# A change to a kernel

A Trainium2 kernel in raw Bass. Each change is traced through the code before it is run; then its result is given, and at the end why.

## The inputs

From the reference program:

~~~python
D_MODEL = 1024
BATCH = 1
SEQ = 512
DEPTH = 2
N_META = 16
N_EVEN = (DEPTH + 1) // 2
N_ODD = DEPTH // 2
LRU_WIDTH = D_MODEL // 2
LRU_HEADS = 4
LRU_HEAD_DIM = LRU_WIDTH // LRU_HEADS
CONV_WIDTH = 4
LRU_C = 8.0
MLA_HEADS = 8
MLA_NOPE = 64
MLA_ROPE = 32
MLA_V = 64
MLA_Q_RANK = D_MODEL // 4
MLA_KV_RANK = D_MODEL // 8
ATTN_BLOCK = 128
EVEN_IN = 2 * LRU_WIDTH + MLA_Q_RANK + MLA_KV_RANK + MLA_ROPE
EVEN_MIX = LRU_WIDTH + MLA_HEADS * MLA_V
RET_HEADS = 4
RET_QK_DIM = D_MODEL // RET_HEADS
RET_V_DIM = 2 * RET_QK_DIM
RET_CHUNK = 128
RET_IN = 2 * RET_HEADS * RET_QK_DIM + 2 * RET_HEADS * RET_V_DIM
RET_MIX = RET_HEADS * RET_V_DIM
D_FF = 4 * D_MODEL
ROPE_BASE = 10000.0
DN_ALPHA = (2 * DEPTH) ** 0.25
DN_BETA = (8 * DEPTH) ** -0.25
EPS = 1e-5
NEG_INF = -1e30
N_MIXERS = 2
N_CONV_LAYERS = (DEPTH + N_MIXERS - 1) // N_MIXERS
N_ATTN_LAYERS = DEPTH // N_MIXERS
CONV_WIDTH_2 = 3
N_HEADS = 16
KV_LATENT = 128
N_IDX_HEADS = 8
IDX_DIM = 64
TOPK_MAX = 256
def setup_inputs(seed=0):
    out = dict(first_inputs(seed))
    for name, value in second_inputs(seed + 1).items():
        if name != "x":
            out[name + "_2"] = value
    return out
def setup_inputs(seed=0):
    import zlib
    import numpy as np
    out = dict(_drawn_inputs(seed))
    spreads = {}
    factors = {'ev_b_rg_a': 8.0,
     'ev_b_rg_x': 8.0,
     'ev_q_norm_g': 8.0,
     'ev_kv_norm_g': 8.0,
     'kv_norm_g_2': 8.0,
     'kidx_ln_g_2': 8.0,
     'kidx_ln_b_2': 8.0,
     'router_bg_2': 8.0,
     'router_be_2': 7.974}
    for name, (base, spread) in spreads.items():
        noise = np.random.default_rng([zlib.crc32(name.encode()), seed]).standard_normal(out[name].shape)
        drawn = base * np.exp(spread * noise) if base else spread * noise
        out[name] = __import__('jax').numpy.asarray(drawn.astype(out[name].dtype))
    for name, factor in factors.items():
        out[name] = (out[name] * factor).astype(out[name].dtype)
    return out
~~~

## The kernel

This version passes the check below. Parts that the changes do not touch are left out, as marked.

~~~python
import math
from contextlib import ExitStack, nullcontext
import numpy as np
import concourse.bass as bass
from concourse import mybir
F = mybir.dt.float32
FR = mybir.dt.float32r
U = mybir.dt.uint32
I = mybir.dt.int32
ALU = mybir.AluOpType
ACT = mybir.ActivationFunctionType
AX = mybir.AxisListType.X
T1 = 528
T2 = 512
# ... lines 15 to 30 left out
class Signal:
# ... lines 32 to 35 left out
    def mark(self, *keys, by=1):
        self.n += by
        for k in keys:
            self.at[k] = self.n
        return self.sem, by
# ... lines 41 to 45 left out
    def __getitem__(self, key):
        return self.sem, self.at.get(key, 0)
# ... lines 48 to 60 left out
class Engine:
# ... lines 62 to 66 left out
    def wait_ge(self, sem, n):
        if not self.real or self.seen.get(sem.name, 0) >= n:
            return
        assert n > 0, sem.name
        self.e.wait_ge(sem, n)
        self.seen[sem.name] = n
# ... lines 73 to 76 left out
    def act(self, o, i, fn, scale=1.0, bias=0.0, acc=None):
        if acc is None:
            return self.e.activation(o, i, fn, bias=bias, scale=scale)
        return self.e.activation(o, i, fn, bias=bias, scale=scale, accum_out=acc)
# ... lines 81 to 86 left out
    def ts(self, o, a, s1, s2, op0, op1=None):
        if op1 is None:
            return self.e.tensor_scalar(o, a, s1, None, op0)
        return self.e.tensor_scalar(o, a, s1, s2, op0, op1)
    def stt(self, o, a, s, b, op0, op1):
        return self.e.scalar_tensor_tensor(out=o, in0=a, scalar=s, in1=b, op0=op0, op1=op1)
# ... lines 93 to 104 left out
class Ring:
    def __init__(self, places, where, emptied):
        self.places = places
        self.holder = [None] * len(places)
        self.n = 0
        self.where = where
        self.emptied = emptied
    def take(self, e, key):
        i = self.n % len(self.places)
        self.n += 1
        if self.holder[i] is not None:
            self.emptied(e, self.holder[i])
        self.holder[i] = key
        self.where[key] = self.places[i]
        return self.places[i]
    def drain(self, e):
        for i, key in enumerate(self.holder):
            if key is not None:
                self.emptied(e, key)
            self.holder[i] = None
def program(nc, A, out):
    ctx = ExitStack()
    with ctx:
# ... lines 128 to 143 left out
        tmpA = sb("tmpA", [128, 6, T1])
# ... lines 145 to 149 left out
        ps = ctx.enter_context(nc.psum_tensor("ps", [128, 4096], F))
# ... lines 151 to 174 left out
        def split(u, T, p0=0, p1=128):
            if T == T1:
                return [(u[p0:p1, 512 * a:512 * a + 264], 264 * a, 264 * a + 264) for a in range(2)]
            return [(u[p0:p1, 0:T2], 0, T2)]
        def whole(u, T, p0=0, p1=128):
            if T == T1:
                return halves(u[p0:p1, :])[:, :, 0:264]
            return u[p0:p1, 0:T2]
# ... lines 183 to 193 left out
        Bd = nc.dram_tensor("bias_rows", (16, 640), F, kind="Internal").ap()
# ... lines 195 to 201 left out
        tb_in = [signal(f"tb{i}_in") for i in range(4)]
# ... lines 203 to 211 left out
        dve_init, dve_lru, dve_ln, dve_soft, dve_rot, dve_ret, dve_rows, dve_dsa, dve_route, dve_moe = (
            signal("dve_" + n) for n in
            ("init", "lru", "ln", "soft", "rot", "ret", "rows", "dsa", "route", "moe"))
        act_lru, act_ln, act_soft, act_ret, act_rows, act_dsa, act_moe = (
            signal("act_" + n) for n in ("lru", "ln", "soft", "ret", "rows", "dsa", "moe"))
        pool_lru, pool_ln, pool_rot, pool_rows, pool_moe = (
# ... lines 218 to 221 left out
        every += [const_in, vrow_in, x_in, rope_in, gate_in, grow_in, rot_in, decay_in, gb_in, bias_in, norm_in,
# ... lines 223 to 225 left out
                  act_dsa, act_moe, pool_lru, pool_ln, pool_rot, pool_rows, pool_moe]
        U_ = {}
        def emptied(e, key):
# ... lines 229 to 233 left out
        C8 = [(256 * i, 256) for i in range(8)]
        CX = [(512, 256), (768, 256), (1024, 256), (1280, 128), (0, 256), (256, 256)]
        CC = [(c + 256 * j, 256) for j in range(4) for c in (1024, 2048, 0)]
        LOADS = []
# ... lines 238 to 251 left out
        def need_mlp(l):
            for hf in range(2):
                need(A["mlp_w1"][l], 0, 8, [(2048 * hf + c, n) for c, n in C8])
# ... lines 255 to 277 left out
        need(W_AT, 0, 8, [(2432, 256)] + C8)
# ... lines 279 to 283 left out
        def load(e, n):
            srcs, _ = LOADS[n]
# ... lines 286 to 317 left out
        def split_lo(e):
            p = e.part
            if p == len(PARTS):
                return
            e.part += 1
            hi, lo = halves_of(p)
            e.wait_ge(*w_hi[p])
            e.tt(lo, part_view(p), hi.bitcast(F), ALU.subtract).then_inc(*w_lo.mark(p))
        def dense(e, stage, cols, K, rhs, T, units):
# ... lines 327 to 330 left out
            def by_upper(p, k, kg, u):
                xh, _, ev, _ = rhs(kg + k)
# ... lines 333 to 336 left out
            def by_lower(p, k, kn, kg, u, key):
                _, xl, _, ev = rhs(kg + k)
# ... lines 339 to 376 left out
        def dense_all(*a):
            for _ in dense(*a):
                pass
# ... lines 380 to 411 left out
        def start_act(e):
            e.wait_ge(*dve_init["vrow"])
            r = 0
            for name, n in VROWS:
                a = A[name]
                a = a if len(a.shape) == 2 else a[0]
                if name == "ev_conv_w" or name == "conv_k_2":
                    src = a.rearrange("w (r c) -> (w r) c", c=128)
                else:
                    src = a.rearrange("l (r c) -> (l r) c", c=128)
                e.dma(vrow[r:r + n, :], src).then_inc(*vrow_in.land("all"))
# ... lines 423 to 425 left out
            for f in range(8):
# ... lines 427 to 432 left out
                emptied(e, ("x", f))
                e.acp(HS[:, 0, f, :], hT[:, f, :]).then_inc(*x_hi.mark(("x", f)))
            e.wait_ge(*dve_emptied["vt"])
        def start_dve(e):
# ... lines 437 to 439 left out
            e.mset(tmpA[:, :, :], 0.0).then_inc(*dve_init.mark("tmp"))
            e.wait_ge(*const_in["all"])
            for f in range(8):
                if f == 5:
                    split_lo(e)
                    split_lo(e)
# ... lines 446 to 478 left out
        S, Q, SQ0, SQ1, MU, RS = (tmpA[:, i, :] for i in range(6))
# ... lines 480 to 499 left out
        def even_pe(e, units):
            units.drain(e)
            main, side = (Ring([PS[i] for i in x], U_, emptied) for x in ((0, 1), (2, 3)))
            for m in dense(e, "win", CX[:4], 8, even_x, T1, main):
# ... lines 504 to 512 left out
            for m in dense(e, "win", CX[4:], 8, even_x, T1, main):
# ... lines 514 to 528 left out
        def rms_act(e, what):
            srcs, n = RMS[what]
            for i, x in enumerate(srcs):
# ... lines 532 to 534 left out
                emptied(e, ("win", (8, 9, 10)[(what == "kv") * 2 + i]))
# ... lines 536 to 538 left out
            e.act(halves(MU), whole(U_["rms", what], T1), ACT.Sqrt, scale=1.0 / n, bias=eps5).then_inc(
                *act_emptied.mark(("rms", what)))
        def even_act(e):
            e.act(sm[:, 12:16], lam, ACT.Abs).then_inc(*act_lru.mark())
            e.wait_ge(*act_lru.now)
            e.act(sm[:, 12:16], sm[:, 12:16], ACT.Exp, scale=-1.0).then_inc(*act_lru.mark())
            e.wait_ge(*act_lru.now)
            e.act(sm[:, 12:16], sm[:, 12:16], ACT.Ln, bias=1.0).then_inc(*act_lru.mark("gam"))
            for m in range(4, 11):
# ... lines 548 to 562 left out
                if m == 10:
                    for c in range(4):
                        e.wait_ge(*dve_lru["d", c])
                        e.act(RG[:, c, :], RG[:, c, :], ACT.Sqrt, scale=-1.0).then_inc(*act_lru.mark(("mult", c)))
# ... lines 567 to 580 left out
        def even_dve(e):
            e.ts(sm[:, 16:20], lam, 0.0, 8.0, ALU.min, ALU.mult).then_inc(*dve_lru.mark())
            e.wait_ge(*act_lru["gam"])
            e.wait_ge(*dve_lru.now)
            e.stt(gam, sm[:, 12:16], -8.0, sm[:, 16:20], ALU.mult, ALU.add).then_inc(*dve_lru.mark("gam"))
            for m in range(4, 11):
                split_lo(e)
# ... lines 588 to 591 left out
                if m < 8:
                    c = m - 4
                    cw = [vec("ev_conv_w", 4 * j + c) for j in range(4)]
                    emptied(e, ("win", m))
                    e.wait_ge(*pool_lru["pad"])
                    e.ts(XC[:, c, :], pR[:, c, 0:T1], cw[0], vec("ev_conv_b", c), ALU.mult, ALU.add).then_inc(
                        *dve_lru.mark())
                    for j in range(1, 4):
                        e.wait_ge(*dve_lru.now)
                        e.stt(XC[:, c, :], pR[:, c, j:j + T1], cw[j], XC[:, c, :], ALU.mult, ALU.add).then_inc(
                            *dve_lru.mark(("conv", c)))
                if 5 <= m < 9:
                    c = m - 5
                    e.wait_ge(*act_emptied["r", c])
                    e.ts(RG[:, c, :], RG[:, c, :], gam[:, c:c + 1], None, ALU.mult).then_inc(*dve_lru.mark(("a", c)))
                if m == 9:
                    for c in range(4):
# ... lines 609 to 613 left out
                        e.stt(RG[:, c, :], XC[:, c, :], 1.0, RG[:, c, :], ALU.add, ALU.mult).then_inc(
# ... lines 615 to 619 left out
            for m in range(4):
                split_lo(e)
                if m == 0:
                    e.wait_ge(*act_emptied["rms", "q"])
                    e.recip(RS, MU).then_inc(*dve_lru.mark())
                    for i in range(2):
                        e.wait_ge(*dve_lru.now)
                        e.stt(pQ[:, i, :], pQ[:, i, :], vec("ev_q_norm_g", i), RS, ALU.mult, ALU.mult).then_inc(
                            *dve_lru.mark(("pQ", i)))
                if m == 1:
# ... lines 630 to 633 left out
                    e.stt(pKV, pKV, vec("ev_kv_norm_g", 0), RS, ALU.mult, ALU.mult).then_inc(*dve_lru.mark("pKV"))
# ... lines 635 to 674 left out
        OT = tmpA[:, 0:5, 0:512]
        rots = (tmpA[0:96, 5, :], P0[0:96, 0, :])
# ... lines 677 to 685 left out
        def mla_pe(e, units):
# ... lines 687 to 711 left out
            kb = Ring([PS[0], PS[1]], U_, emptied)
            tb = Ring([BANK[4], BANK[5]], U_, emptied)
            ob = Ring([BANK[6], BANK[7]], U_, emptied)
            for x in range(-3, 40):
                if x + 3 < 40:
                    h, i, t0, tn, n = qblock(x + 3)
                    u = kb.take(e, ("s", x + 3))
# ... lines 719 to 725 left out
                if 0 <= x + 1 < 40:
                    h, i, t0, tn, n = qblock(x + 1)
                    u = tb.take(e, ("pt", x + 1))
# ... lines 729 to 733 left out
                if x >= 0:
                    h, i, t0, tn, n = qblock(x)
                    if i == 0:
                        u_o = ob.take(e, ("o", h))
# ... lines 738 to 746 left out
                if x > 10 and x % 10 == 1:
                    turn_out_pe(e, kb, x // 10 - 1)
            turn_out_pe(e, kb, 3)
            kb.drain(e)
            tb.drain(e)
            ob.drain(e)
        def turn_out_pe(e, kb, f):
            u = kb.take(e, ("out", f))
# ... lines 755 to 758 left out
            kb.n += 1
        def mla_act(e):
# ... lines 761 to 765 left out
            for x in range(-3, 40):
                if 0 <= x + 2 < 40:
# ... lines 768 to 772 left out
                    e.act(P0[0:tn, (x + 2) % 3, 0:n], U_["s", x + 2][0:tn, 0:n], ACT.Exp, scale=SC96, bias=negm,
# ... lines 774 to 792 left out
        def mla_dve(e):
# ... lines 794 to 809 left out
            for x in range(-3, 40):
                if 0 <= x + 2 < 40:
# ... lines 812 to 819 left out
                    e.ts(negm, negm, -SC96, None, ALU.mult).then_inc(*dve_soft.mark(("max", x + 2)))
# ... lines 821 to 825 left out
                if x >= 0 and x % 5 == 4:
# ... lines 827 to 829 left out
                    for j in range(5):
# ... lines 831 to 833 left out
                        e.ts(OT[0:jn, j, 64 * h:64 * h + 64], u[0:jn, 64 * j:64 * j + 64], sm[0:jn, c:c + 1], None,
# ... lines 835 to 850 left out
        def sum_dve(e, stage, m, alpha):
            x = hT[:, m, :]
            e.wait_ge(*summed[stage, m])
            e.stt(fit(x, T1), fit(x, T1), alpha, whole(U_[stage, m], T1), ALU.mult, ALU.add).then_inc(
# ... lines 855 to 915 left out
        def ln_dve(e, l):
# ... lines 917 to 927 left out
            e.ts(sq, sq, 0.0, 1e-5, ALU.max, ALU.add).then_inc(*dve_ln.mark())
# ... lines 929 to 931 left out
            for i, (t0, tn) in enumerate(TT):
                e.ts(SQ0[:, t0:t0 + tn], ident[:, 128 - tn:128], rs[:, i:i + 1], None, ALU.mult).then_inc(
# ... lines 934 to 940 left out
            for m in range(8):
# ... lines 942 to 946 left out
                e.stt(halves(x), halves(x), vec(g + "_g", 8 * c + m), whole(U_["rs", l], T1), ALU.mult,
# ... lines 948 to 959 left out
        def mlp_pe(e, units, l):
            for hf in range(2):
                dense_all(e, ("w1", l), [(2048 * hf + 256 * i, 256) for i in range(8)], 8, ln_x(2 * l), T1, units)
                dense_all(e, ("w2", l, hf), C4, 16, half_x(l, hf), T1, units)
            ln_pe(e, units, 2 * l + 1)
        def mlp_act(e, l):
            for hf in range(2):
                for m in ups(hf):
# ... lines 968 to 972 left out
                    e.act(halves(x), whole(U_[("w1", l), m], T1), ACT.Relu).then_inc(*act_emptied.mark((("w1", l), m)))
# ... lines 974 to 980 left out
        def out_splits(e, split, m):
            for _ in range(1 if m % 2 else 3):
                split(e)
        def mlp_dve(e, l):
            for hf in range(2):
                for m in ups(hf):
                    i, x = m % 16, (MU, RS)[m % 2]
                    split_lo(e)
# ... lines 989 to 991 left out
                for m in range(8):
                    out_splits(e, split_lo, m)
# ... lines 994 to 1002 left out
        def out0_pe(e, units):
            dense_all(e, ("out", 0), C4, 8, mix0_x, T1, units)
# ... lines 1005 to 1010 left out
        def out0_dve(e):
            for m in range(8):
                split_lo(e)
# ... lines 1014 to 1024 left out
        vT = tmpA[:, 0:4, :]
        ta0, ta1 = tmpA[:, 4, :], tmpA[:, 5, :]
# ... lines 1027 to 1042 left out
        def ret_pe(e, units):
            for h in range(4):
                for n, m in enumerate(dense(e, "od", qk_cols(h), 8, ln_x(1), T1, units)):
                    if n == 2 and h > 0:
                        ret_norm_pe(e, units, h - 1)
                dense_all(e, "od", vg_cols(h), 8, ln_x(1), T1, units)
                for i, (t0, tn) in enumerate(TT):
                    u = units.take(e, ("vt", h, i))
                    for f in range(4):
                        emptied(e, ("od", 16 + 4 * h + f))
# ... lines 1053 to 1063 left out
                for f in range(4):
                    u = units.take(e, ("o", h, f))
                    for i in range(5):
                        emptied(e, ("vt", h, i))
# ... lines 1068 to 1076 left out
            dense_all(e, ("out", 1), C4, 16, mix1_x, T1, units)
# ... lines 1078 to 1087 left out
        def ret_scaled_act(e, h):
            e.wait_ge(*normed["ret", h])
            e.act(halves(ta0), whole(U_["rms", h], T1), ACT.Sqrt, scale=1.0 / 512, bias=eps5).then_inc(
# ... lines 1091 to 1146 left out
        def ret_dve(e):
            for h in range(4):
                for n, m in enumerate(tiles(qk_cols(h))):
                    split_lo(e)
# ... lines 1151 to 1162 left out
                for z in (0, 2):
                    x1, x2 = qk[:, z, :], qk[:, z + 1, :]
                    m = (2 * h if z == 0 else 8 + 2 * h)
                    emptied(e, ("od", m))
# ... lines 1167 to 1169 left out
                    emptied(e, ("od", m + 1))
# ... lines 1171 to 1176 left out
                for m in tiles(vg_cols(h)):
                    split_lo(e)
# ... lines 1179 to 1185 left out
                for j, (j0, jn) in enumerate(TT):
                    e.wait_ge(*scored["ret", h, j])
                    e.wait_ge(*decay_in[h])
                    e.stt(sT[0:jn, j, j0:T1], U_["s", h, j][0:jn, j0:T1], 1.0 / 16.0, Dt[0:jn, 0:T1 - j0], ALU.mult,
# ... lines 1190 to 1200 left out
            for m in range(8):
                out_splits(e, split_lo, m)
# ... lines 1203 to 1239 left out
        def backwards(a):
            (p, _), (_, n) = a.ap
# ... lines 1242 to 1244 left out
        def rows_x(l):
            if l == 0:
                return lambda k: (HS[:, 0, k, 16:T1], HS[:, 1, k, 16:T1], x_hi["ln", 3, k], x_lo_pool["ln", 3, k])
            return lambda k: (HS[:, 0, k, 16:T1], HS[:, 1, k, 16:T1], x_hi["rows", k], x_lo["rows", k])
        def proj_pe(e, units, l, K, rhs):
            def turn(m):
                u = units.take(e, ("turn", l, m))
                emptied(e, (("proj", l), m))
                for t in range(4):
                    q = e.tp(u[:, 128 * t:128 * t + 128], tmpA[:, m % 2, 128 * t:128 * t + 128], ident)
                q.then_inc(*turned.mark(("turn", l, m)))
            for m in dense(e, ("proj", l), C4, K, rhs, T2, units):
# ... lines 1257 to 1259 left out
        def proj_act(e, l, K):
            for m in range(8):
# ... lines 1262 to 1268 left out
                e.acp(tmpA[:, m % 2, 0:512], U_[("proj", l), m][:, 0:512]).then_inc(*act_emptied.mark((("proj", l), m)))
        def proj_dve(e, l, K):
            def add(m):
# ... lines 1272 to 1276 left out
                else:
                    e.wait_ge(*pool_rows["x", 1, 3])
                e.stt(x, x, ALPHA, U_["turn", l, m][:, 0:512].rearrange("p (a b) -> p a b", a=4), ALU.mult,
# ... lines 1280 to 1284 left out
            for m in range(8):
                if K == 16:
                    out_splits(e, split_lo, m)
                else:
                    split_lo(e)
# ... lines 1290 to 1304 left out
        def centre_dve(e, t, key):
# ... lines 1306 to 1309 left out
            if t % 2 == 0:
                e.ts(X[:, t, :], X[:, t, :], mv[:, 0:1], rs, ALU.subtract, ALU.mult).then_inc(
                    *dve_rows.mark(("centred", key, t)))
            else:
                e.stt(mv[:, 0:1], mv[:, 0:1], -1.0, rs, ALU.mult, ALU.mult).then_inc(*dve_rows.mark(("shift", key, t)))
        def centre_act(e, t, key):
            st, mv, rs = stats(t)
            if t % 2:
                e.wait_ge(*dve_rows["shift", key, t])
                e.act(X[:, t, :], X[:, t, :], ACT.Identity, scale=rs, bias=mv[:, 0:1]).then_inc(
# ... lines 1320 to 1336 left out
        def turn_act(e, key, parts):
            for f in range(1, 8, 2):
                g, b = factors(key, f)
                e.wait_ge(*turned["x", key, 3, f])
                e.act(xT(f), turn_bank(key, f), ACT.Identity, scale=g, bias=b).then_inc(
                    *act_emptied.mark(("bank", key, f // 2), ("xT", key, f)))
            if parts:
                for f in range(8):
                    emptied(e, ("xT", key, f))
                    e.acp(HS[:, 0, f, 16:T1], xT(f)).then_inc(*x_hi.mark(("rows", f)))
        def turn_dve(e, key, parts):
            for f in range(0, 8, 2):
                g, b = factors(key, f)
                e.wait_ge(*turned["x", key, 3, f])
                e.ts(xT(f), turn_bank(key, f), g, b, ALU.mult, ALU.add).then_inc(
# ... lines 1352 to 1357 left out
        def turn_pool(e, key):
# ... lines 1359 to 1361 left out
            for t in range(4):
# ... lines 1363 to 1365 left out
                e.tt(x, x, GB[:, 0, :], ALU.mult).then_inc(*pool_rows.mark())
                e.wait_ge(*pool_rows.now)
                e.tt(x, x, GB[:, 1, :], ALU.add).then_inc(*pool_rows.mark(("x",) + (KEYN[key],) + (t,)))
# ... lines 1369 to 1392 left out
        def bias_row():
            return tmpA[:, 0, 288:360]
        def finish_sp(e, l):
# ... lines 1396 to 1401 left out
            else:
                load_gb(e, (1, 0), pool_rows["x", 1, 3])
# ... lines 1404 to 1408 left out
        def conv_pe(e, units):
            dense_all(e, "conv", CC, 8, rows_x(0), T2, units)
# ... lines 1411 to 1417 left out
                        q = e.tp(u[:, 128 * f:128 * f + 128], hT[:, 4 * hf + f, 16 + 128 * t:144 + 128 * t], ident)
                    q.then_inc(*turned.mark(("rows", t, hf)))
            proj_pe(e, units, 0, 8, conv_y)
            finish_pe(e, units, 0)
        def conv_act(e):
            for m in CMS:
                i = m % 2
                split_hi(e)
                if 8 <= m < 16:
                    e.wait_ge(*summed["conv", m])
                    if m >= 10:
                        e.wait_ge(*dve_emptied["conv", m + 6])
                    e.acp(tmpA[:, i, 0:512], U_["conv", m][:, 0:512]).then_inc(*act_emptied.mark(("conv", m)))
                if m < 8:
                    e.wait_ge(*dve_emptied["conv", m])
                    e.acp(YS[:, 0, m, 0:512], tmpA[:, 2 + i, 0:512]).then_inc(*x_hi.mark(("conv", m)))
            e.wait_ge(*dve_emptied["vt2"])
            for t in range(4):
                e.wait_ge(*turned["rows", t, 1])
                e.acp(X[:, t, 512:1024], U_["rows", t, 1][:, 0:512]).then_inc(*act_emptied.mark(("rows", t, 1)))
            proj_act(e, 0, 8)
            finish_act(e, 0)
        def conv_dve(e):
            for m in CMS:
                i = m % 2
                split_lo(e)
                v = tmpA[:, 2 + i, 0:512]
                if m >= 16:
                    f = m - 16
                    e.wait_ge(*summed["conv", m])
                    e.wait_ge(*act_emptied["conv", m - 8])
                    e.wait_ge(*pool_rows["pad"])
                    e.tt(ub[:, i, 2:514], tmpA[:, i, 0:512], U_["conv", m][:, 0:512], ALU.mult).then_inc(
                        *dve_emptied.mark(("conv", m)))
                    e.wait_ge(*dve_emptied["conv", m])
                    if f >= 2:
                        e.wait_ge(*x_lo["conv", f - 2])
                    e.ts(v, ub[:, i, 0:512], vec("conv_k_2", f), None, ALU.mult).then_inc(*dve_rows.mark())
                    for j in (1, 2):
                        e.wait_ge(*dve_rows.now)
                        e.stt(v, ub[:, i, j:j + 512], vec("conv_k_2", 8 * j + f), v, ALU.mult, ALU.add).then_inc(
                            *dve_rows.mark(("conv", f)))
                if m < 8:
                    e.wait_ge(*summed["conv", m])
                    e.wait_ge(*dve_rows["conv", m])
                    e.tt(v, v, U_["conv", m][:, 0:512], ALU.mult).then_inc(*dve_emptied.mark(("conv", m)))
                    e.wait_ge(*x_hi["conv", m])
                    e.tt(YS[:, 1, m, 0:512], v, YS[:, 0, m, 0:512].bitcast(F), ALU.subtract).then_inc(
                        *x_lo.mark(("conv", m)))
            e.wait_ge(*turned["vt2"])
            e.cp(VT2, U_["vt2"][:, 0:64]).then_inc(*dve_emptied.mark("vt2"))
            e.ts(r64, iota[:, 0:64], -1.0, 64.0, ALU.mult, ALU.add).then_inc(*dve_rows.mark())
            e.ts(r8, iota[:, 0:8], -1.0, 8.0, ALU.mult, ALU.add).then_inc(*dve_rows.mark())
            for t in range(4):
                e.wait_ge(*turned["rows", t, 0])
                e.cp(X[:, t, 0:512], U_["rows", t, 0][:, 0:512]).then_inc(*dve_emptied.mark(("rows", t, 0)))
            proj_dve(e, 0, 8)
            finish_dve(e, 0)
        def conv_pool(e):
            e.wait_ge(*summed[("w2", 1, 1), 7])
            e.mset(ub[:, :, 0:2], 0.0).then_inc(*pool_rows.mark("pad"))
            finish_pool(e, 0)
        ar.at = base - 2048
        oB = ar.take(8, 512)
        oT = [hT[:, k, 0:512] for k in range(8)] + [oB[:, k, :] for k in range(8)]
        madd = ar.take(4, 512)
        ckvT = ar.take(512)
        ckv = ar.take(4, 128)
        kix = ar.take(4, 72)
        kT = ar.take(512)
        G3 = ar.take(256)
        qi = ar.take(4, 512)
        scs = [None] + [ar.take(128 * (i + 1)) for i in range(1, 4)]
# ... lines 1491 to 1501 stand in the diff
            us = [units.take(e, (key, i)) for i in range(2)]
            v = view_of(named[load_key], n, 8)
            e.wait_ge(*loaded(named[load_key]))
            for t in range(4):
                o = us[t // 2][:, 512 * (t % 2):512 * (t % 2) + n]
                for k in range(8):
                    if t == 0:
                        emptied(e, ("xT", key[1], k))
                    q = e.mm(o, xT(k)[:, 128 * t:128 * t + 128], v[:, k, :], k == 0, k == 7)
                q.then_inc(*summed.mark((key, t), *([load_key] if t == 3 else [])))
        def tok_out(key, t, n):
            return U_[key, t // 2][:, 512 * (t % 2):512 * (t % 2) + n]
        KV = ("kv", (0, 1))
        def dsa_pe(e, units):
            tok_pe(e, units, KV, 200, "kv")
            dense_all(e, "qi", [(2176, 256), (2432, 256)], 8, rows_x(1), T2, units)
            u = units.take(e, "kvt")
            for t in range(4):
                e.wait_ge(*dve_dsa["ckv", t])
                q = e.tp(u[:, 128 * t:128 * t + 128], ckv[:, t, :], ident)
            q.then_inc(*turned.mark("ckv"))
            for t in range(4):
                e.wait_ge(*dve_dsa["kix", t])
                q = e.tp(u[0:64, 512 + 128 * t:640 + 128 * t], kix[:, t, 0:64], ident)
            q.then_inc(*turned.mark("kix"))
# ... lines 1527 to 1549 stand in the diff
                    e.wait_ge(*act_emptied["q", h])
                    e.wait_ge(*act_dsa["ckvT"])
                    e.mm(u[:, 0:n], oT[h][:, 128 * r:128 * r + 128], ckvT[:, 0:n], True, True).then_inc(
                        *scored.mark(("dsa", x + 3)))
                if 0 <= x + 1 < 64:
                    r = (x + 1) % 4
                    u = tb.take(e, ("dp", x + 1))
                    e.wait_ge(*dve_dsa["p", x + 1])
                    for j in range(r + 1):
                        q = e.tp(u[:, 128 * j:128 * j + 128], P[:, (x + 1) % 3, 128 * j:128 * j + 128], ident)
                    q.then_inc(*turned.mark(("dp", x + 1)))
                if x >= 0:
                    h, r = x // 4, x % 4
                    if r == 0:
                        u_o = ob.take(e, ("do", h))
                    e.wait_ge(*act_emptied["dp", x])
                    for j in range(r + 1):
# ... lines 1567 to 1586 stand in the diff
                o = tok_out(KV, t, 200)
                ss, rs = sm[:, 160 + t:161 + t], sm[:, 168 + t:169 + t]
                e.wait_ge(*summed[KV, t])
                e.acp(ckv[:, t, :], o[:, 0:128]).then_inc(*act_dsa.mark(("ckv", t)))
                e.acp(kix[:, t, :], o[:, 128:200]).then_inc(*act_emptied.mark((KV, t // 2), ("kix", t)))
                e.wait_ge(*act_dsa["ckv", t])
                e.act(scs[1][:, 0:128], ckv[:, t, :], ACT.Square, acc=ss).then_inc(*act_dsa.mark(("ss", t)))
                e.wait_ge(*act_dsa["ss", t])
                e.act(rs, ss, ACT.Sqrt, scale=1.0 / 128, bias=eps6).then_inc(*act_dsa.mark(("rs", t)))
                e.wait_ge(*dve_dsa["var", t])
                e.act(sm[:, 184:185], sm[:, 183:184], ACT.Sqrt, bias=eps5).then_inc(*act_dsa.mark(("krs", t)))
            for m in range(17, 21):
                split_hi(e)
                if m % 2:
                    e.wait_ge(*summed["qi", m])
                    e.acp(qi[:, m - 17, :], U_["qi", m][:, 0:512]).then_inc(*act_emptied.mark(("qi", m)))
            e.wait_ge(*turned["ckv"])
            e.acp(ckvT, U_["kvt"][:, 0:512]).then_inc(*act_dsa.mark("ckvT"))
            e.wait_ge(*turned["kix"])
            e.acp(kT[0:64, :], U_["kvt"][0:64, 512:1024]).then_inc(*act_dsa.mark())
            e.acp(kT[64:128, :], U_["kvt"][0:64, 512:1024]).then_inc(*act_emptied.mark("kvt"))
# ... lines 1608 to 1626 stand in the diff
                    mx, den, inv = soft_cols(x + 2)
                    e.wait_ge(*dve_dsa["max", x + 2])
                    e.act(p, p, ACT.Exp, bias=mx, acc=den).then_inc(*act_dsa.mark(("exp", x + 2)))
                if 0 <= x + 1 < 64:
                    n = 128 * ((x + 1) % 4 + 1)
                    e.wait_ge(*turned["dp", x + 1])
                    if x + 1 >= 2:
                        e.wait_ge(*weighed["dsa", x - 1])
                    e.acp(PTd[:, (x + 1) % 2, 0:n], U_["dp", x + 1][:, 0:n]).then_inc(*act_emptied.mark(("dp", x + 1)))
                if x >= 0 and x % 4 == 3:
                    e.wait_ge(*weighed["dsa", x])
                    e.acp(oT[x // 4], U_["do", x // 4][:, 0:512]).then_inc(*act_emptied.mark(("do", x // 4)))
            e.wait_ge(*act_emptied["do", 15])
            for k in range(16):
                e.acp((HS, YS)[k // 8][:, 0, k % 8, 0:512], oT[k]).then_inc(*x_hi.mark(("dsa", k)))
            proj_act(e, 1, 16)
            finish_act(e, 1)
        def soft_cols(x):
            c = 192 + 4 * (x % 3)
            return sm[:, c:c + 1], sm[:, c + 1:c + 2], sm[:, c + 2:c + 3]
        def dsa_dve(e):
            for t in range(4):
                rs, k = sm[:, 168 + t:169 + t], kix[:, t, 0:64]
                st, mv = sm[:, 176:182], sm[:, 182:184]
                e.wait_ge(*act_dsa["rs", t])
                e.recip(rs, rs).then_inc(*dve_dsa.mark())
                e.wait_ge(*dve_dsa.now)
                e.wait_ge(*norm_in["g"])
                e.stt(ckv[:, t, :], ckv[:, t, :], rs, G3[:, 0:128], ALU.mult, ALU.mult).then_inc(
                    *dve_dsa.mark(("ckv", t)))
                e.wait_ge(*act_emptied["kix", t])
                if t > 0:
                    e.wait_ge(*act_dsa["krs", t - 1])
                e.e.bn_stats(st, k).then_inc(*dve_dsa.mark())
                e.wait_ge(*dve_dsa.now)
                e.e.bn_aggr(mv, st).then_inc(*dve_dsa.mark(("var", t)))
                e.wait_ge(*act_dsa["krs", t])
                e.recip(sm[:, 185:186], sm[:, 184:185]).then_inc(*dve_dsa.mark())
                e.wait_ge(*dve_dsa.now)
                e.ts(k, k, mv[:, 0:1], sm[:, 185:186], ALU.subtract, ALU.mult).then_inc(*dve_dsa.mark())
                e.wait_ge(*dve_dsa.now)
                e.tt(k, k, G3[:, 128:192], ALU.mult).then_inc(*dve_dsa.mark())
                e.wait_ge(*dve_dsa.now)
                e.tt(k, k, G3[:, 192:256], ALU.add).then_inc(*dve_dsa.mark(("kix", t)))
                w = kix[:, t, 64:72]
                e.ts(w, w, 8.0 ** -0.5, None, ALU.mult).then_inc(*dve_dsa.mark(("w", t)))
            for m in range(17, 21):
                split_lo(e)
                if m % 2 == 0:
# ... lines 1676 to 1700 stand in the diff
                    e.wait_ge(*dve_dsa.now)
                    e.e.match_replace(wk[:, 0:n], m8, src[:, 0:n], SENT).then_inc(*dve_dsa.mark())
                    e.wait_ge(*dve_dsa.now)
                    src = wk
# ... lines 1705 to 1720 stand in the diff
                    p = P[:, (x + 2) % 3, 0:n]
                    mx, den, inv = soft_cols(x + 2)
                    e.wait_ge(*scored["dsa", x + 2])
                    e.wait_ge(*tb_in[h % 4][h])
                    if x + 2 >= 3:
                        e.wait_ge(*turned["dp", x - 1])
                    e.stt(p, U_["ds", x + 2][:, 0:n], SC128, backwards(TB[:, h % 4, 0:n]), ALU.mult, ALU.add).then_inc(
                        *dve_emptied.mark(("ds", x + 2)))
                    e.wait_ge(*dve_emptied["ds", x + 2])
                    e.e.tensor_tensor_reduce(p, p, madd[:, r, 0:n], 1.0, SENT, ALU.add, ALU.max, mx).then_inc(
                        *dve_dsa.mark())
                    e.wait_ge(*dve_dsa.now)
                    e.ts(mx, mx, -1.0, None, ALU.mult).then_inc(*dve_dsa.mark(("max", x + 2)))
                if 0 <= x + 1 < 64:
                    p = P[:, (x + 1) % 3, 0:128 * ((x + 1) % 4 + 1)]
                    mx, den, inv = soft_cols(x + 1)
                    e.wait_ge(*act_dsa["exp", x + 1])
                    e.recip(inv, den).then_inc(*dve_dsa.mark())
                    e.wait_ge(*dve_dsa.now)
                    e.ts(p, p, inv, None, ALU.mult).then_inc(*dve_dsa.mark(("p", x + 1)))
            for k in range(16):
                e.wait_ge(*x_hi["dsa", k])
                H_ = (HS, YS)[k // 8]
                e.tt(H_[:, 1, k % 8, 0:512], oT[k], H_[:, 0, k % 8, 0:512].bitcast(F), ALU.subtract).then_inc(
                    *x_lo.mark(("dsa", k)))
            proj_dve(e, 1, 16)
            finish_dve(e, 1)
        def dsa_pool(e):
            for h in range(16):
                i = h % 4
                src = bass.AP(Bd.tensor, 640 * h, [[1, 128], [1, 512]])
                e.wait_ge(*lut_out["all"])
                e.wait_ge(*dve_rows["y1", (0, 1), 3])
                if h >= 4:
                    e.wait_ge(*dve_emptied["ds", 4 * (h - 4) + 3])
                e.dma(TB[:, i, :], src).then_inc(*tb_in[i].land(h))
            finish_pool(e, 1)
        def dsa_sp(e):
            e.wait_ge(*dve_rows["y1", (0, 1), 3])
            e.dma(G3[:, 0:128], spread(A["kv_norm_g_2"], 0, 128)).then_inc(*norm_in.land())
            e.dma(G3[:, 128:192], spread(A["kidx_ln_g_2"], 0, 64)).then_inc(*norm_in.land())
            e.dma(G3[:, 192:256], spread(A["kidx_ln_b_2"], 0, 64)).then_inc(*norm_in.land("g"))
        ar.at = base
        xg = ar.take(NG, 512)
        xgT = ar.take(2, 4, 128)
        hs = ar.take(2, 256)
        hhT = ar.take(2, 2, CAP)
        yy = ar.take(3, 512)
        ovw = ar.take(3, 2048)
        ar.at = base
        yl = ar.take(6, 1024)
        YL = [(yl[:, 2 * t, :], yl[:, 2 * t + 1, :]) for t in range(3)] + [(HX[:, 0:1024], HX[:, 1024:2048])]
        flat = tmpA[:, :, :].rearrange("p a b -> p (a b)")
        at = [0]
        def tk(n):
            v = flat[:, at[0]:at[0] + n]
            at[0] += n
            assert at[0] <= 6 * T1
            return v
        lg = tk(4 * 72).rearrange("p (a b) -> p a b", a=4)
        bb = tk(72)
        em, big, E_ = tk(256), tk(512), tk(512)
        Es = tk(256).rearrange("p (a b) -> p a b", a=4)
        cum = tk(320).rearrange("p (a b) -> p a b", a=5)
        ext, inc, ovb, jk = tk(64), tk(64), tk(64), tk(64)
        Pk, Bk = big[:, 0:256].rearrange("p (a b) -> p a b", a=2), em[:, 0:2 * NB].rearrange("p (a b) -> p a b", a=2)
        g8, oh, x8 = tk(32), tk(32), tk(32)
        m1, m2, gv, ev_, gs, t4, x4 = (tk(4) for _ in range(7))
        eif, pos, ovk, qv = (tk(8) for _ in range(4))
        bl = tk(8)
        idv, idw, idx_ = tk(NB), tk(NB), tk(NB)
        oe = tk(16)
        ig = smu[:, 32:32 + NB]
# ... lines 1794 to 1825 left out
        def moe_load(e, l, n):
# ... lines 1827 to 1835 left out
            if c == 2:
                src, dst = W.rearrange("(p o) n -> p o n", o=2), v.rearrange("p (o n) -> p o n", o=2)
            else:
                src, dst = W.rearrange("(h p o) n -> p h (o n)", h=2, o=4), v.rearrange("p (h n) -> p h n", h=2)
            e.dma(dst, src).then_inc(*wsignal(l, n).land(("moe", l, n)))
# ... lines 1841 to 1846 left out
        def route_pe(e, units, l):
# ... lines 1848 to 1855 left out
            u = units.take(e, ("idx", l))
            for c in range(8):
                e.wait_ge(*dve_route["onehot", l, c])
                e.mm(u[:, 0:NB], Pk[:, c % 2, :], Bk[:, c % 2, :], c == 0, c == 7).then_inc(*ranked.mark(("idx", l, c)))
        def turn_rows(e, units, key, src):
            v = src.rearrange("s (p o) -> s o p", o=4)
# ... lines 1862 to 1875 left out
        def turn_h(e, units, key, src):
            v = src[CAP:2 * CAP, :].rearrange("s (p o) -> s o p", o=2)
# ... lines 1878 to 1922 left out
        def moe_act(e, l):
# ... lines 1924 to 1927 left out
            for x in range(-1, 65):
# ... lines 1929 to 1940 left out
                if x == 2:
                    for t in range(4):
                        e.wait_ge(*rows_out[l])
                        e.wait_ge(*pool_rows["x", 2 * l, 3])
                        e.act(X[:, t, :], X[:, t, :], ACT.Identity, scale=ALPHA).then_inc(*act_moe.mark(("alpha", l)))
# ... lines 1946 to 1952 left out
        def route_dve(e, l):
# ... lines 1954 to 1982 left out
            e.ts(g8, oh, -SENT, SENT, ALU.mult, ALU.add).then_inc(*step.mark())
# ... lines 1984 to 1989 left out
            for k, mk in enumerate((m1, m2)):
# ... lines 1991 to 2000 left out
                e.ts(eif[:, 4 * k:4 * k + 4], ev_, -1.0, 64.0, ALU.mult, ALU.add).then_inc(*step.mark())
                e.wait_ge(*step.now)
                if k == 0:
                    e.stt(em, ek_, SENT, em, ALU.mult, ALU.add).then_inc(*step.mark())
# ... lines 2005 to 2013 left out
            e.ts(ext, cnt, float(CAP), None, ALU.is_gt).then_inc(*step.mark())
            for i in range(2, 512 // CAP):
                e.wait_ge(*step.now)
                e.stt(ext, cnt, float(CAP * i), ext, ALU.is_gt, ALU.add).then_inc(*step.mark())
# ... lines 2018 to 2031 left out
            e.ts(qv, pos, float(CAP), None, ALU.is_ge).then_inc(*step.mark())
            for i in range(2, 512 // CAP):
                e.wait_ge(*step.now)
                e.stt(qv, pos, float(CAP * i), qv, ALU.is_ge, ALU.add).then_inc(*step.mark())
            e.wait_ge(*step.now)
            e.stt(pos, qv, -float(CAP), pos, ALU.mult, ALU.add).then_inc(*step.mark())
            e.wait_ge(*step.now)
            e.stt(bl, ovk, 63.0, qv, ALU.add, ALU.add).then_inc(*step.mark())
# ... lines 2040 to 2042 left out
            e.ts(qv, qv, 1.0, None, ALU.min).then_inc(*step.mark())
# ... lines 2044 to 2048 left out
            for c in range(8):
                if c >= 2:
                    e.wait_ge(*ranked["idx", l, c - 2])
                e.ts(Pk[:, c % 2, :], slot_of, pos[:, c:c + 1], None, ALU.is_equal).then_inc(*step.mark())
                e.ts(Bk[:, c % 2, :], iota[:, 0:NB], bl[:, c:c + 1], aid[:, c:c + 1], ALU.is_equal, ALU.mult).then_inc(
                    *step.mark(("onehot", l, c)))
            e.wait_ge(*ranked["idx", l, 7])
            e.cp(idv, U_["idx", l][:, 0:NB]).then_inc(*dve_emptied.mark(("idx", l)))
            e.wait_ge(*dve_emptied["idx", l])
            e.ts(idw, idv, 0.0, BIG + 1.0, ALU.is_equal, ALU.mult).then_inc(*step.mark())
            e.wait_ge(*step.now)
            e.stt(idv, idv, -1.0, idw, ALU.add, ALU.add).then_inc(*step.mark())
            e.wait_ge(*step.now)
            e.ts(idx_, idv, 512.0, -512.0, ALU.is_ge, ALU.mult).then_inc(*step.mark())
# ... lines 2063 to 2065 left out
            e.ts(idx_, idx_, 2.0, half, ALU.mult, ALU.add).then_inc(*step.mark())
            e.wait_ge(*step.now)
            e.cp(ig, idx_).then_inc(*step.mark(("ig", l)))
            e.ts(idw, idv, 2.0, half, ALU.mult, ALU.add).then_inc(*step.mark())
# ... lines 2070 to 2072 left out
            e.ts(t4, x4, 1.0, None, ALU.add).then_inc(*step.mark())
# ... lines 2074 to 2079 left out
        def over_step(e, l, j):
            step = dve_moe
            if j < NOV:
                e.ts(jk, ovb, float(j), None, ALU.is_le).then_inc(*step.mark())
                e.wait_ge(*step.now)
                e.stt(jk, inc, float(j), jk, ALU.is_gt, ALU.mult).then_inc(*step.mark())
# ... lines 2086 to 2123 left out
        def scatter(e, src, b):
            return e.e.indirect_dma_start(Yh, bass.IndirectOffsetOnAxis(ap=isc[:, b:b + 1], axis=0), src, None,
                                          bounds_check=2047, oob_is_err=False)
        def moe_pool(e, l):
            for t in range(4):
                e.wait_ge(*pool_rows["x", 2 * l, t])
# ... lines 2130 to 2167 left out
        def over_sp(e, l, j):
# ... lines 2169 to 2171 left out
            for c in range(3):
                W = EW[l][c][bass.ds(x, 1), :, :] if e.real else EW[l][c][0:1, :, :]
# ... lines 2174 to 2179 left out
        def over_pe(e, l, j):
            units = Ring(PS, U_, emptied)
# ... lines 2182 to 2228 left out
        def combine_dve(e, l, last):
# ... lines 2230 to 2242 left out
            for t in range(4):
                e.wait_ge(*y_in[t][l])
                e.stt(X[:, t, :], YL[t][0], wt[:, t:t + 1], X[:, t, :], ALU.mult, ALU.add).then_inc(*dve_rows.mark())
                e.wait_ge(*dve_rows.now)
                e.stt(X[:, t, :], YL[t][1], wt[:, 4 + t:5 + t], X[:, t, :], ALU.mult, ALU.add).then_inc(
# ... lines 2248 to 2255 left out
        def combine_sp(e, l):
# ... lines 2257 to 2264 left out
            load_gb(e, (l, 1), pool_rows["x", 2 * l, 3])
        PS = [ps[:, 1024 * i:1024 * i + 1024] for i in range(4)]
        BANK = [ps[:, 512 * i:512 * i + 512] for i in range(8)]
        def tensor(e):
            units = Ring(PS, U_, emptied)
# ... lines 2270 to 2311 left out
        def pool(e):
# ... lines 2313 to 2325 left out
            for t in range(3):
                e.wait_ge(*dve_rows["g", t])
                e.tt(X[:, t, :], X[:, t, :], GB[:, 1, :], ALU.add).then_inc(*pool_rows.mark(("out", t)))
        def sync(e):
# ... lines 2330 to 2347 left out
            for t in range(4):
                e.wait_ge(*(pool_rows if t < 3 else dve_rows)["out", t])
# ... lines 2350 to 2357 left out
        def _(e):
            tensor(Engine(e, True))
        @block.scalar
        def _(e):
            scalar(Engine(e, True))
        @block.vector
        def _(e):
            vector(Engine(e, True))
        @block.gpsimd
        def _(e):
            pool(Engine(e, True))
        @block.sync
        def _(e):
# ... lines 2371 to 2432 left out
~~~

## The check

Each version is built for the chip and then run in the instruction-level simulator with its race detector on. The run must end, and the outputs must be finite and agree with the reference within bounds. A version can fail by a data race, a semaphore race, a deadlock, NaN or inf, wrong values, a read of memory that it has not written, or a refusal by the build. The simulator fills memory that was never written with NaN and refuses most reads of bytes that still belong to an earlier tile.

## Change 1, to the kernel above

~~~diff
--- before.py
+++ after.py
@@ -1491,11 +1491,11 @@
         wk = tmpA[:, 2, 0:512]
         m8 = ar.take(8)
         TB = ar.take(4, 512)
-        rl = (tmpA[:, 0, 0:512], tmpA[:, 1, 0:512])
+        rl = [tmpA[:, i, 0:512] for i in (0, 1, 3, 4, 5)]
         P, PTd = tmpA[:, 0:3, 0:512], tmpA[:, 3:5, 0:512]
         SC128 = 128.0 ** -0.5
-        AHEAD = 7
-        QROUNDS = {1 + AHEAD * hp: hp for hp in range(8) if 1 + AHEAD * hp <= 48}
+        QROUNDS = (9, 10, 13, 20, 23, 27, 31, 36, 39, 42, 45)
+        BEFORE = {1: 0, 2: 4, 3: 8}
         def kv_tok(k):
             return xT(k)
         def tok_pe(e, units, key, n, load_key):
@@ -1527,23 +1527,23 @@
             e.wait_ge(*act_emptied["kvt"])
             for i in range(4):
                 emptied(e, ("qi", 17 + i))
+            heads = dense(e, "q", C8, 8, rows_x(1), T2, units)
+            done = 0
             for i in range(1, 4):
+                while done < BEFORE[i]:
+                    done = next(heads) + 1
                 n = 128 * (i + 1)
                 for h in range(8):
                     p = 64 * (h % 2)
                     u = units.take(e, ("idx", i, h))
                     e.mm(u[:, 0:n], qi[p:p + 64, h // 2, 128 * i:128 * i + 128], kT[p:p + 64, 0:n], True,
                          True).then_inc(*scored.mark(("idx", i, h)))
-            for hp in range(HPS):
-                dense_all(e, "q", [(256 * hp, 256)], 8, rows_x(1), T2, units)
+            for _ in heads:
+                pass
             units.drain(e)
-            kb, tb, ob, qb = (Ring([BANK[i], BANK[i + 1]], U_, emptied) for i in (0, 2, 4, 6))
-            hp = HPS
+            kb, tb, ob = (Ring([BANK[i], BANK[i + 1]], U_, emptied) for i in (0, 2, 4))
             for x in range(-3, 64):
                 if x + 3 < 64:
-                    if hp < 8 and (x + 3) % 8 == 4:
-                        dense_all(e, "q", [(256 * hp, 256)], 8, rows_x(1), T2, qb)
-                        hp += 1
                     h, r = (x + 3) // 4, (x + 3) % 4
                     n = 128 * (r + 1)
                     u = kb.take(e, ("ds", x + 3))
@@ -1567,20 +1567,20 @@
                         q = e.mm(u_o[:, 128 * r:128 * r + 128], ckv[:, j, :], PTd[:, x % 2, 128 * j:128 * j + 128], j == 0,
                                  j == r)
                     q.then_inc(*weighed.mark(("dsa", x)))
-            for r_ in (kb, tb, ob, qb):
+            for r_ in (kb, tb, ob):
                 r_.drain(e)
             proj_pe(e, units, 1, 16, dsa_y)
             finish_pe(e, units, 1)
-        HPS = len(QROUNDS)
         def dsa_y(k):
             H_ = (HS, YS)[k // 8]
             return H_[:, 0, k % 8, 0:512], H_[:, 1, k % 8, 0:512], x_hi["dsa", k], x_lo["dsa", k]
-        def project_act(e, hp):
-            for m in (2 * hp, 2 * hp + 1):
+        def project_act(e, ms):
+            for m in ms:
                 split_hi(e)
                 e.wait_ge(*summed["q", m])
                 if m == 0:
                     e.wait_ge(*summed["kv"])
+                    e.wait_ge(*pool_rows["x", 1, 3])
                 e.acp(oT[m], U_["q", m][:, 0:512]).then_inc(*act_emptied.mark(("q", m)))
         def dsa_act(e):
             for t in range(4):
@@ -1608,19 +1608,14 @@
             for i in range(1, 4):
                 n = 128 * (i + 1)
                 for h in range(8):
+                    y = 8 * i + h
                     e.wait_ge(*scored["idx", i, h])
-                    if (i, h) >= (1, 2):
-                        e.wait_ge(*dve_dsa["rl", (8 * i + h - 2) // 8, (h - 2) % 8])
-                    e.act(rl[h % 2][:, 0:n], U_["idx", i, h][:, 0:n], ACT.Relu, scale=0.125).then_inc(
+                    if y >= 13:
+                        e.wait_ge(*dve_dsa["rl", (y - 5) // 8, (y - 5) % 8])
+                    e.act(rl[y % 5][:, 0:n], U_["idx", i, h][:, 0:n], ACT.Relu, scale=0.125).then_inc(
                         *act_emptied.mark(("idx", i, h)))
-            e.wait_ge(*pool_rows["x", 1, 3])
-            for hp in range(HPS):
-                project_act(e, hp)
-            hp = HPS
+                project_act(e, range(BEFORE[i], BEFORE.get(i + 1, 16)))
             for x in range(-3, 64):
-                if x + 3 < 64 and hp < 8 and (x + 3) % 8 == 4:
-                    project_act(e, hp)
-                    hp += 1
                 if 0 <= x + 2 < 64:
                     r = (x + 2) % 4
                     p = P[:, (x + 2) % 3, 0:128 * (r + 1)]
@@ -1676,25 +1671,24 @@
                     e.wait_ge(*summed["qi", m])
                     e.cp(qi[:, m - 17, :], U_["qi", m][:, 0:512]).then_inc(*dve_emptied.mark(("qi", m)))
             e.cp(madd[:, 0, 0:128], tri).then_inc(*dve_dsa.mark(("madd", 0)))
+            rounds = 0
             for i in range(1, 4):
                 n = 128 * (i + 1)
                 sc = scs[i]
                 for h in range(8):
-                    wc = kix[:, i, 64 + h:65 + h]
+                    wc, y = kix[:, i, 64 + h:65 + h], 8 * i + h
                     e.wait_ge(*act_emptied["idx", i, h])
                     if h == 0:
                         e.wait_ge(*dve_dsa["w", i])
-                        e.ts(sc[:, 0:n], rl[0][:, 0:n], wc, None, ALU.mult).then_inc(*dve_dsa.mark(("rl", i, h)))
+                        e.ts(sc[:, 0:n], rl[y % 5][:, 0:n], wc, None, ALU.mult).then_inc(*dve_dsa.mark(("rl", i, h)))
                     else:
                         e.wait_ge(*dve_dsa["rl", i, h - 1])
-                        e.stt(sc[:, 0:n], rl[h % 2][:, 0:n], wc, sc[:, 0:n], ALU.mult, ALU.add).then_inc(
+                        e.stt(sc[:, 0:n], rl[y % 5][:, 0:n], wc, sc[:, 0:n], ALU.mult, ALU.add).then_inc(
                             *dve_dsa.mark(("rl", i, h)))
                 e.wait_ge(*dve_dsa["rl", i, 7])
                 e.tt(sc[:, n - 128:n], sc[:, n - 128:n], tri, ALU.add).then_inc(*dve_dsa.mark(("sc", i)))
-            rounds = 0
-            for i in range(1, 4):
-                n = 128 * (i + 1)
-                src = scs[i]
+                split_lo(e)
+                src = sc
                 e.wait_ge(*dve_dsa["sc", i])
                 for r in range(16):
                     e.e.max(m8, src[:, 0:n]).then_inc(*dve_dsa.mark())
@@ -1705,16 +1699,12 @@
                     rounds += 1
                     if rounds in QROUNDS:
                         split_lo(e)
-                        split_lo(e)
                 e.ts(madd[:, i, 0:n], wk[:, 0:n], SENT, NEG, ALU.not_equal, ALU.mult).then_inc(
                     *dve_dsa.mark(("madd", i)))
             e.wait_ge(*dve_dsa["madd", 3])
-            hp = HPS
             for x in range(-3, 64):
-                if x + 3 < 64 and hp < 8 and (x + 3) % 8 == 4:
+                if x in (0, 1):
                     split_lo(e)
-                    split_lo(e)
-                    hp += 1
                 if 0 <= x + 2 < 64:
                     h, r = (x + 2) // 4, (x + 2) % 4
                     n = 128 * (r + 1)
~~~

### Trace

1. Hunks in order.
- `rl` grows from tmpA rows 0,1 to rows 0,1,3,4,5. `QROUNDS` becomes 11 single rounds; `BEFORE` is new.
- `dsa_pe` draws dense "q" from one generator `heads` between the "idx" blocks. The in-loop dense and ring `qb` (banks 6,7) go.
- `project_act` takes a range of m. Its wait on `pool_rows["x",1,3]` moves inside, at m == 0.
- `dsa_act` uses `rl[y % 5]`, waits five back, and calls `project_act` after each i.
- `dsa_dve` merges scoring and top-k rounds per i, adds a `split_lo` after each i, one per listed round, and one each at x = 0 and x = 1.

2. Split totals. Old DVE: rounds 1,8,15,22,29,36,43 give seven pairs, 14, plus 2 at x = 1, total 16. New: 3 + 11 + 2 = 16. ACT: ranges 0-3, 4-7, 8-15 give 16 calls. The part counters leave the stage where they did before.

3. Five-slot `rl`, ACT writing against DVE reading. i=1 has y = 8..15: y=8 takes index 3 (tmpA 4), 9 takes tmpA 5, 10 row 0, 11 row 1, 12 row 3. y=13 returns to tmpA 4 and waits `rl` (1,0), its last reader. y=16 (row 1) waits (1,3), which is y=11 on row 1. y=31 waits (3,2), which is y=26. DVE waits `act_emptied["idx", i, h]` before reading. Both sides use width n = 256, 384, 512. Every reuse is ordered, and every byte read was written.

4. Do rows 3, 4, 5 still have earlier users? Conv's `v` uses rows 2,3, and the routing scratch lies over tmpA from row 0 on, those rows included. ACT's first write waits `scored["idx",1,0]`. PE reaches that matmul after `emptied(("qi", 18))` and `(("qi", 20))`, which DVE marks inside `dsa_dve`, past its conv and routing work. Conv's x_lo reads were also consumed by the projection. No printed other reader remains open.

5. Later owners of those rows. DVE writes P rows 0..2 after its own last `rl` reads and after the `madd` 3 wait. ACT writes PTd (rows 3,4) at x = -1 after `turned["dp",0]`, which follows DVE's `p` 0. Ordered.

6. Merged DVE loop. `wk` is row 2, outside `rl`. `src = sc` is read after `wait_ge(*dve_dsa["sc", i])`. At i=2, does `match_replace` overwrite `wk` while `madd` 1 still reads it? The `dve_dsa.now` wait between max and replace counts past `madd` 1. The same wait protects `m8`. Nothing stale on this engine, even though the Trainium skill's VectorE page warns that DRAIN does not protect a same-engine read after write.

7. Moved pool wait. The old code waited before the first `oT` copy. In the new code, m == 0 is the first projected tile and its wait stands before `e.acp(oT[m]...)`. `summed["kv"]` also precedes it, and `summed["q",0]` implies the hi and lo rows derived from `xT` were ready. Copies into `oT` are protected.

8. PE order: idx 1, q0-3, idx 2, q4-7, idx 3, q8-15. `done = next(heads) + 1` stops at m=3 and m=7, both ends of a 256-column pair. Could the suspended generator hold a unit? Eight idx takes wrap the four-unit ring, so a unit held for q4 would hang. The body of `dense` is left out, and the printed lines show no such advance take. A stop at a pair end is the natural boundary.

9. Low splits against PE need. `start_dve` prints two `split_lo` calls before the stages, so calls run two parts ahead. For idx 2, q3 needs call 2; four calls come before DVE's i=2 scoring. For idx 3, q7 needs call 6; nine precede it. For the x loop, q15 needs call 14, which is at round 45, before `scored["dsa",0]` is awaited. The calls at x = 0, 1 serve the next projection. This direction closes, and it would close only with a lead of at least two.

10. Low splits against high splits, since `split_lo` waits `w_hi[p]`. Before DVE's i=2 scoring: 1 + 3 (rounds 9,10,13) = 4 calls, against ACT's 4. Call 5 follows i=2 scoring, and ACT's call 5 follows its i=2 Relus. Fine. Before i=3 scoring DVE makes 5 + 4 (rounds 20,23,27,31) = 9. ACT has made only 8 before its i=3 Relus, and at y = 29 it waits `rl` (3,0), which stands behind DVE's ninth call. If both leads were two, DVE would wait for a high part that ACT produces after y = 31: a cycle. If ACT's start makes one more `split_hi` than DVE's two, the ninth high part exists already. The ACT start lines that set this lead are left out, so the cycle is conditional rather than shown.

11. PE after the heads. `units.drain(e)` empties all units before `kb`, `tb`, `ob` use banks 0-5; banks 6,7 stay idle. `act_emptied["q", h]` is still awaited before each score. All q copies precede ACT's attention loop, so no wait lost its marker. No bank is shared by two live rings.

12. Weighing. Data order holds: the riskiest new access is the Relu write into tmpA rows 3-5, closed by the wait on `rl` five back and the qi dependencies. The liveness risk is round 31's ninth `split_lo`, with the suspended `heads` behind it. Both depend on unseen lines. The printed lines establish no failure, so the forecast is a pass with marked doubt, and a deadlock is the likeliest alternative.

Verdict before the run: it passes the check (chance of passing: 62 in 100).

### Result

The version deadlocked.

~~~text
DeadlockException: Deadlock detected!
simulate(): machine quiescent with 46 timeline(s) still parked — deadlock:
  core 0 I-16291: parked on SemWait { wait: SyncWait { sync_type: semaphore, id: 157, ant_name: Some("s_act_emptied"), wait_mode: sem_ge_imm, wait_value: Some(511), wait_reg: None }, receive_overhead_ns: 29 }
  core 0 
~~~

## Trying a fix

Step 10 found this cycle: round 31 in `QROUNDS` is DVE's ninth `split_lo`, before `rl` (3,0). The message, cut after its first wait, names only `s_act_emptied` at 511, likely PE behind ACT's stalled Relu y = 29. The repair must put call nine after i=3 scoring, keeping eleven rounds.

~~~diff
--- before.py
+++ after.py
@@ -1495,5 +1495,5 @@
         P, PTd = tmpA[:, 0:3, 0:512], tmpA[:, 3:5, 0:512]
         SC128 = 128.0 ** -0.5
-        QROUNDS = (9, 10, 13, 20, 23, 27, 31, 36, 39, 42, 45)
+        QROUNDS = (9, 10, 13, 20, 23, 27, 33, 36, 39, 42, 45)
         BEFORE = {1: 0, 2: 4, 3: 8}
         def kv_tok(k):
~~~

With 33 for 31, DVE makes eight calls before i=3 scoring, matching ACT's eight. Calls nine to fourteen follow that scoring, so `rl` (3,0) no longer waits for ACT's ninth part. The total stays 16, and q7 still has its low parts from call six. The remaining risk is that `dense`, whose body is left out, holds a unit for q4 or q8 while suspended; that would show as another wait on `s_act_emptied`. Chance of passing: 76 in 100.

The patched version passed the check.

The run confirms that moving round 31's split cures the deadlock; the patched version was not run on a chip. It gives up that split's place among the i = 2 rounds. The try's "must put call nine after i=3 scoring" is too strict: following `rl` (3,2) would do, since y = 31 waits for nothing later. That PE held the parked wait is a guess. That both leads are equal is inferred from the two runs, since the ACT start lines that set its lead are left out.

## Why change 1 failed

The rule comes from the code: in `split_lo`, `e.wait_ge(*w_hi[p])` holds the Vector queue until the Scalar engine has split the same part. Before the change, all rounds followed all scoring, so no Relu could wait behind a round's split.

A chip would hang too: the semaphore waits are unsatisfiable, which the Trainium skill's page on debugging hangs lists as a cause of kernel hangs.

The trace in hindsight. Step 10 reached the cause but left the cycle conditional on ACT's start not making one more `split_hi` than DVE's two, and step 12 turned that doubt into a forecast of a pass. An extra lead for ACT was never shown; the runs are consistent with there being none.

The printed code does not settle the lead, but its counts gave reason to doubt a pass. Before the i = 2 scoring the counts are 4 and 4, while before i = 3 they are 9 and 8. Moving one round past 32 makes them 8 and 8, as the patched version does.

Step 2's equal totals of 16 say nothing about the order inside the stage. Step 9 examined only whether low splits came early enough for PE, where the fault was one coming too early.

To carry over. When paired split calls on two engines are interleaved with a bounded buffer exchange, compare their running counts, with the leads they enter the stage with, at every point where one engine waits for the other; equal totals do not rule out a cycle. A consumer's call moved too early can deadlock as surely as one moved too late.
